# A change to a kernel

A Trainium2 kernel in Tile. Each change is traced through the code before it is run; then its result is given, and at the end why.

## The inputs

From the reference program:

~~~python
D_MODEL = 1024
BATCH = 1
SEQ = 1024
DEPTH = 1
NSA_HEADS = 8
NSA_KV_GROUPS = 2
NSA_HPG = NSA_HEADS // NSA_KV_GROUPS
NSA_HEAD_DIM = 64
N_NSA_BRANCH = 3
CMP_LEN = 32
CMP_STRIDE = 16
CMP_HIDDEN = 128
SLC_LEN = 64
SLC_TOPK = 16
WINDOW = 512
Q_BLOCK = 128
FORCE_SCORE = 1.0e4
GLA_HEADS = 4
GLA_DK = 64
GLA_DV = 128
GLA_GATE_RANK = 16
GLA_GATE_TAU = 16.0
GLA_CHUNK = 64
ROPE_THETA = 500000.0
ROPE_DIM = NSA_HEAD_DIM // 4
D_FF = (8 * D_MODEL + 3 * 256 - 1) // (3 * 256) * 256
EPS = 1e-6
NEG_INF = -1e30
NSA_Q_COLS = NSA_HEADS * NSA_HEAD_DIM
NSA_KV_COLS = N_NSA_BRANCH * 2 * NSA_KV_GROUPS * NSA_HEAD_DIM
NSA_GATE_COLS = NSA_HEADS * N_NSA_BRANCH
GLA_QK_COLS = GLA_HEADS * GLA_DK
GLA_V_COLS = GLA_HEADS * GLA_DV
MERGE_COLS = 2 * D_MODEL
IN_COLS = NSA_Q_COLS + NSA_KV_COLS + NSA_GATE_COLS + 2 * GLA_QK_COLS + 2 * GLA_V_COLS + GLA_GATE_RANK + MERGE_COLS
kernel_name = 'hybrid_nsa_gla_gated_merge_block'
_drawn_inputs = setup_inputs
def setup_inputs(seed: int = 0) -> dict:
    key = jax.random.key(seed)
    ks = jax.random.split(key, 20)
    L = DEPTH
    def nrm(k, shape, scale):
        return jax.random.normal(k, shape, jnp.float32) * scale
    flat_blk = CMP_LEN * NSA_HEAD_DIM
    return {
        'x': nrm(ks[0], (BATCH, SEQ, D_MODEL), 1.0),
        'norm_mix': 1.0 + nrm(ks[1], (L, D_MODEL), 0.02),
        'w_in': nrm(ks[2], (L, D_MODEL, IN_COLS), D_MODEL ** -0.5),
        'cmp_pe_k': nrm(ks[3], (L, CMP_LEN, NSA_HEAD_DIM), 0.1),
        'cmp_pe_v': nrm(ks[4], (L, CMP_LEN, NSA_HEAD_DIM), 0.1),
        'cmp_k_w1': nrm(ks[5], (L, flat_blk, CMP_HIDDEN), flat_blk ** -0.5),
        'cmp_k_w2': nrm(ks[6], (L, CMP_HIDDEN, NSA_HEAD_DIM), CMP_HIDDEN ** -0.5),
        'cmp_v_w1': nrm(ks[7], (L, flat_blk, CMP_HIDDEN), flat_blk ** -0.5),
        'cmp_v_w2': nrm(ks[8], (L, CMP_HIDDEN, NSA_HEAD_DIM), CMP_HIDDEN ** -0.5),
        'gla_gate_w2': nrm(ks[9], (L, GLA_GATE_RANK, GLA_QK_COLS), GLA_GATE_RANK ** -0.5),
        'gla_gate_b': nrm(ks[10], (L, GLA_QK_COLS), 0.1),
        'gla_norm': 1.0 + nrm(ks[11], (L, GLA_DV), 0.02),
        'w_up_nsa': nrm(ks[12], (L, NSA_Q_COLS, D_MODEL), NSA_Q_COLS ** -0.5),
        'w_up_gla': nrm(ks[13], (L, GLA_V_COLS, D_MODEL), GLA_V_COLS ** -0.5),
        'w_out': nrm(ks[14], (L, D_MODEL, D_MODEL), D_MODEL ** -0.5),
        'norm_ffn': 1.0 + nrm(ks[15], (L, D_MODEL), 0.02),
        'w_ffn_gate': nrm(ks[16], (L, D_MODEL, D_FF), D_MODEL ** -0.5),
        'w_ffn_up': nrm(ks[17], (L, D_MODEL, D_FF), D_MODEL ** -0.5),
        'w_ffn_down': nrm(ks[18], (L, D_FF, D_MODEL), D_FF ** -0.5),
        'norm_final': 1.0 + nrm(ks[19], (D_MODEL,), 0.02),
    }
def setup_inputs(seed=0):
    import zlib
    import numpy as np
    out = dict(_drawn_inputs(seed))
    spreads = {}
    factors = {'norm_mix': 3.578,
     'cmp_pe_k': 8.0,
     'cmp_pe_v': 20.92,
     'gla_gate_b': 3.536,
     'gla_norm': 7.603,
     'norm_ffn': 11.771,
     'norm_final': 8.021}
    for name, (base, spread) in spreads.items():
        noise = np.random.default_rng([zlib.crc32(name.encode()), seed]).standard_normal(out[name].shape)
        drawn = base * np.exp(spread * noise) if base else spread * noise
        out[name] = jnp.asarray(drawn.astype(out[name].dtype))
    for name, factor in factors.items():
        out[name] = (out[name] * factor).astype(out[name].dtype)
    return out
~~~

## The kernel

This version passes the check below. Parts that the changes do not touch are left out, as marked.

~~~python
from collections import deque
from contextlib import ExitStack
import numpy as np
import concourse.bass as bass
import concourse.tile as tile
from concourse import mybir
from concourse._compat import with_exitstack
F32 = mybir.dt.float32
F32R = mybir.dt.float32r
BF = mybir.dt.bfloat16
U8 = mybir.dt.uint8
AF = mybir.ActivationFunctionType
OP = mybir.AluOpType
AX = mybir.AxisListType.X
T, D, DFF = 1024, 1024, 2816
NK, NB, NF, NM = D // 128, T // 128, DFF // 128, D // 128
# ... lines 17 to 21 left out
EPS = 1e-6
NEG = -1e30
ROPE_THETA, ROPE_DIM = 500000.0, 16
NP, MH = NF // 2, NM // 2
# ... lines 26 to 31 left out
def constants():
    c = np.zeros((128, NCONST), np.float32)
    r = np.arange(128)[:, None]
    j = np.arange(128)[None, :]
    c[:, CI:CI + 128] = r == j
    c[:, CTRI:CTRI + 128] = (r <= j) / 16.0
    n = np.arange(64)[None, None, :]
    t = np.arange(NB)[None, :, None] * 128 + np.arange(128)[:, None, None]
    ok = (n * CSTRIDE + CLEN - 1 <= t) & (n < NCMP)
    c[:, CCMP:CCMP + 512] = np.where(ok, 0.0, NEG).reshape(128, 512)
    c[:, CMUL:CMUL + 64] = ok[:, 0]
    for i, h in enumerate(LEVELS):
        q = np.arange(64)[None, :]
        c[:, CLEV + 64 * i:CLEV + 64 * (i + 1)] = (r // (2 * h) == q // h) & (r % (2 * h) < h)
    late, edge = np.where(j <= r, 0.0, NEG), np.where(j > r, 0.0, NEG)
    c[:, CMS:CMS + 512] = halves(np.concatenate([np.zeros((128, 896)), late], 1))
    c[:, CMW:CMW + 320] = halves(np.concatenate([edge, np.zeros((128, 384)), late], 1))
    return c
def halves(m):
    bits = np.ascontiguousarray(m, np.float32).view(np.uint32) >> 16
    return (bits[:, 0::2] | (bits[:, 1::2] << 16)).astype(np.uint32).view(np.float32)
def rope_tables():
    half = ROPE_DIM // 2
    inv = np.float32(ROPE_THETA) ** (-np.arange(half, dtype=np.float32) / np.float32(half))
    ang = np.arange(T, dtype=np.float32)[:, None] * inv[None, :].astype(np.float32)
    cos, sin = np.cos(ang).T, np.sin(ang).T
    out = np.zeros((128, 2, T), np.float32)
# ... lines 59 to 65 left out
class Fill:
    def __init__(self):
        self.q, self.credit = deque(), 0.0
    def add(self, items):
# ... lines 70 to 90 left out
class Plan:
    def __init__(self, brs, fill, unit):
        self.fill, self.unit = fill, unit
        self.t, self.free = 0.0, dict(A=0.0, D=0.0, P=0.0)
# ... lines 95 to 117 left out
    def prepare(self):
        u = self.prep.popleft()[:2]
        self.unit(*u)
        t = self.on("D", self.t, 600.0)
# ... lines 122 to 135 left out
    def score(self):
# ... lines 137 to 144 left out
        self.s.pop(0)
        pf = self.p.pop(0) if b.br else 0.0
        m = n if b.br else 4
        t = self.on("D", max(self.t, pf), 65 * m + 1.041 * w * m)
# ... lines 149 to 151 left out
        t = self.on("D", t, 150.0)
        t = max(self.on("D", t, 130 + 0.52 * w if b.br else 330.0), self.on("A", t, 187 + 0.833 * w) if b.br and n == 2 else 0.0)
# ... lines 154 to 162 left out
    def turn(self):
# ... lines 164 to 166 left out
        self.tb.pop(0)
        t = self.on("A", self.t, 50 + 214.0 * n)
        t = self.on("D", t, 68 + 267.0 * n)
# ... lines 170 to 179 left out
    def value(self):
# ... lines 181 to 183 left out
        if last and b.br == 2 and b.j == 1:
            self.o = max(self.on("A", self.t, 478.0), self.on("D", self.t, 550.0)) + LAT
    def run(self):
        ops = dict(T=(self.turn_at, self.turn), S=(self.score_at, self.score), P=(self.value_at, self.value))
        while self.scores or self.turns or self.pend:
# ... lines 189 to 194 left out
            if self.fill.q and self.d <= self.t and nxt[0] > self.t + WAIT:
# ... lines 196 to 198 left out
                if said == "pause":
                    self.d = self.on("D", self.t, 670.0) + LAT
# ... lines 201 to 206 left out
def layer_kernel(ctx, tc, a, outT):
    nc = tc.nc
    V, S, P, PE, SP = nc.vector, nc.scalar, nc.gpsimd, nc.tensor, nc.sync
    cst = ctx.enter_context(tc.tile_pool(name="cst", bufs=1))
# ... lines 211 to 214 left out
    mcst = tc.alloc_tile_pool(name="mcst", bufs=1)
# ... lines 216 to 247 left out
    def mid(nm, dt=F32, shape=(512,)):
        return cur["pool"].tile([128, *shape], dt, name=nm, tag=cur["tag"], bufs=cur["bufs"])
    def small(nm, dt=F32, shape=(256,)):
        return sb.tile([128, *shape], dt, name=nm, tag="e", bufs=NSMALL)
    def tiny(nm, n, bufs=2):
# ... lines 253 to 255 left out
    def hs(hf):
        return slice(512 * hf, 512 * (hf + 1))
# ... lines 258 to 262 left out
    ones = cst.tile([128, 128], F32, name="ones")
    onesr = cst.tile([128, 128], F32R, name="onesr")
# ... lines 265 to 270 left out
    eps = cst.tile([128, 1], F32, name="eps")
# ... lines 272 to 285 left out
    def part(src, wh, wl, eng=None, wf=None, dma=SP.dma_start):
# ... lines 287 to 290 left out
        (eng or V).tensor_tensor(wl, wf, f(wh), OP.subtract)
# ... lines 292 to 296 left out
    def half_parts(wf, n):
# ... lines 298 to 301 left out
        P.tensor_tensor(tl, wf, f(th), OP.subtract)
# ... lines 303 to 306 left out
        PE.matmul(ps, wh, xh, start=first, stop=False)
        PE.matmul(ps, wh, xl, start=False, stop=False)
        PE.matmul(ps, wl, xh, start=False, stop=last)
    def dense(jobs, two=True, per=1, ready=None):
        w, out = dict(ready or {}), []
        todo = deque((n, o) for n, job in enumerate(jobs) for o in range(0, job[0].shape[1], 4) if (n, o) not in w)
        raw = deque()
        def fetch():
            if todo:
                n, o = todo.popleft()
# ... lines 317 to 339 left out
    def products(getw, bank, xh, xl, w0, evac, fine=False):
        st, out, n = {}, [], len(xh)
        def at(k, i):
            if k + i == 0:
                st["p"] = bank()
            wh, wl = getw(w0 + k)
            w, x = ((wh, xh[k]), (wh, xl[k]), (wl, xh[k]))[i]
            PE.matmul(st["p"], w, x, start=k + i == 0, stop=k == n - 1 and i == 2)
            if k == n - 1 and i == 2:
                evac(st["p"])
# ... lines 350 to 356 left out
    def rms_sums(parts, st):
        for i, blocks in enumerate(parts):
            for b, blk in enumerate(blocks):
                PE.matmul(st[:, b:b + 1], blk, ones[:, 0:1], start=i + b == 0,
                          stop=i == len(parts) - 1 and b == len(blocks) - 1)
    def rms_root(st, n, denom, r, tmp=None):
        v, q = [t[:, :n] for t in tmp or (tiny("nv", 32), tiny("nq", 32))]
        S.activation(q, st[:, :n], AF.Ln, scale=1.0 / denom, bias=eps)
        V.tensor_scalar(v, st[:, :n], -0.5 / denom, -0.5 * EPS, op0=OP.mult, op1=OP.add)
        S.activation(q, q, AF.Exp, scale=-0.5)
        V.tensor_mul(v, v, q)
        V.tensor_mul(v, v, q)
        V.scalar_tensor_tensor(r, v, 1.5, q, op0=OP.add, op1=OP.mult)
    def diagonals(r):
        n, part, out = r.shape[1], r, []
        for i in range(2):
            q = sb.tile([128, 4], F32R, name="rq", bufs=4)[:, :n]
            V.tensor_copy(q, part)
            dg = mid("dg", F32R, (4, 128))[:, :n, :]
            V.tensor_tensor(dg, ident[:, None, :].to_broadcast([128, n, 128]),
                            f(q)[:, :, None].to_broadcast([128, n, 128]), OP.mult)
# ... lines 378 to 382 left out
    def spread(dg, ps):
        for i, t in enumerate(dg):
            PE.matmul(ps, onesr, t, start=i == 0, stop=i == 1)
# ... lines 386 to 390 left out
    def log_sigmoid(out, z, before=None):
# ... lines 392 to 394 left out
        S.activation(out, out, AF.Exp, scale=-1.0)
        S.activation(out, out, AF.Ln, bias=1.0)
        V.scalar_tensor_tensor(out, z, 0.0, out, op0=OP.min, op1=OP.subtract)
    S.dma_start(gains, a["gains"])
    V.memset(ones, 1.0)
    V.memset(eps, EPS)
    V.tensor_copy(onesr, ones)
    V.tensor_scalar(meanr, ones, -1.0 / GDV, None, op0=OP.mult)
# ... lines 403 to 409 left out
    rbc = cst.tile([128, 1024], F32, name="rbc")
# ... lines 411 to 414 left out
    for k in range(NK):
        if k % 2 == 0:
            wh2, wl2 = big("w0h", F32R, (2, 512)), big("w0l", F32R, (2, 512))
        xf, wf = big("xf"), mid("ws")[:, :384]
        th, tl = row("hh", F32R), row("hl", F32R)
        wh, wl = wh2[:, k % 2, :384], wl2[:, k % 2, :384]
        with tc.high_priority():
            load(xf[:, hs(0)], a["xT"][:, k, hs(0)])
            load(wf, a["w_s"][:, k, :])
            load(xf[:, hs(1)], a["xT"][:, k, hs(1)])
            for hf in range(2):
                x, hi = xf[:, hs(hf)], th[:, hs(hf)]
                S.activation(hi, x, AF.Copy, scale=gains[:, 0, k:k + 1])
# ... lines 428 to 431 left out
                V.scalar_tensor_tensor(tl[:, hs(hf)], x, gains[:, 0, k:k + 1], f(hi), op0=OP.mult, op1=OP.subtract)
                if hf == 0:
                    if k < 2:
                        V.tensor_tensor(wl, wf, f(wh), OP.subtract)
                    else:
                        tc.keep_in_program_order(P.tensor_tensor(wl, wf, f(wh), OP.subtract))
# ... lines 438 to 440 left out
        S.activation(ssq if k == 0 else xf, xf, AF.Square)
# ... lines 442 to 449 left out
    hhf = [[t[:, hs(hf)] for t in hh] for hf in range(2)]
    hlf = [[t[:, hs(hf)] for t in hl] for hf in range(2)]
    qg = [big(f"qg{i}", shape=(2, 512)) for i in range(2)]
    kg = [big(f"kg{i}", shape=(2, 512)) for i in range(2)]
    def scaled(dst, ps, hf, s=None):
        if s is None:
            V.tensor_mul(dst, ps, rbc[:, hs(hf)])
        else:
            V.scalar_tensor_tensor(dst, ps, s, rbc[:, hs(hf)], op0=OP.mult, op1=OP.mult)
# ... lines 459 to 464 left out
        for hf in range(2):
# ... lines 466 to 474 left out
    for hf in range(2):
        tc.keep_in_program_order(S.activation(ssh[:, hs(hf)], ssq[:, hs(hf)], AF.Copy))
        V.tensor_tensor(ssl[:, hs(hf)], ssq[:, hs(hf)], f(ssh[:, hs(hf)]), OP.subtract)
    def first_roots():
        for h, sp in enumerate((ps_o(), ps_d())):
            PE.matmul(sp, onesr, ssh[:, hs(h)], start=True, stop=False)
            PE.matmul(sp, onesr, ssl[:, hs(h)], start=False, stop=True)
            rms_root(sp, 512, float(D), rbc[:, hs(h)], [mid("nv"), mid("nq")])
# ... lines 483 to 485 left out
    def root_turned():
        load(rtd, rbc[0:1, :])
# ... lines 488 to 500 left out
    def compress_job(kv):
# ... lines 502 to 510 left out
        def evac(p, hf):
            if hf == 0:
                d["s"] = [big("kst") for _ in range(NG)]
            for g in range(NG):
                r = slice(64 * g, 64 * g + 64)
                t, bc = d["s"][g], rbc[r, hs(hf)]
                V.tensor_mul(t[0:64, hs(hf)], p[r, :], bc)
# ... lines 518 to 521 left out
            if hf == 0:
                b = d["b"] = mid("pb")[:, :128]
                V.tensor_scalar(b, d["w1"][0][:, 0, :], d["pe"][:, 0:1], None, op0=OP.mult)
                for j in range(1, 16):
                    V.scalar_tensor_tensor(b, d["w1"][j // 8][:, j % 8, :], d["pe"][:, j:j + 1], b,
                                           op0=OP.mult, op1=OP.add)
        def hidden(g):
            def fn():
# ... lines 530 to 535 left out
                if g == 1:
                    for h in range(NG):
                        PE.matmul(d["ph"][0:63, bs(h)], ones[:, 0:63], d["b"], start=False, stop=h == NG - 1)
                    x, sg = d["h"], d["e"] = small("hx"), small("hs")
                    V.tensor_copy(x[0:63], d["ph"][0:63, :256])
                    log_sigmoid(sg[0:63], x[0:63])
                    S.activation(sg[0:63], sg[0:63], AF.Exp)
# ... lines 543 to 552 left out
        def second():
# ... lines 554 to 563 left out
            for g in range(NG):
                src = ps[0:64, 64 * g:64 * (g + 1)]
                for o, v in enumerate(vc[g]):
                    r = slice(64 * o, 64 * o + 64)
                    tc.keep_in_program_order(V.tensor_scalar(v, ident, 0.0, None, op0=OP.mult))
                    S.activation(v[r, 0:64], src, AF.Copy)
                    V.tensor_tensor(v[r, 64:128], src, f(v[r, 0:64]), OP.subtract)
# ... lines 571 to 575 left out
    def key_job(br):
        def evac(p, hf):
            if hf == 0:
                ks[br] = [big(f"ks{br}{g}", F32R) for g in range(NG)]
            rc, rs = mid("rc"), mid("rs")
            SP.dma_start(rc, a["rope"][:, 0, hs(hf)])
            SP.dma_start(rs, a["rope"][:, 1, hs(hf)])
            kt, sw = mid("krt"), mid("ksw")
# ... lines 584 to 588 left out
            for g in range(NG):
                r, o = slice(64 * g, 64 * g + 64), slice(64 - 64 * g, 128 - 64 * g)
                k = ks[br][g]
                S.activation(k[r, hs(hf)], kt[r, :], AF.Copy)
                V.tensor_tensor(k[o, hs(hf)], kt[r, :], f(k[r, hs(hf)]), OP.subtract)
        return a["w_t"][6 + br], proj(evac)
    def token_weights(src, ncol, per):
        parts, t = [], {}
        def load(k):
# ... lines 598 to 601 left out
            part(src[:, k, :], wh, wl, wf=mid("wt") if ncol > NA else None)
            parts.append((wh, wl))
        return [(0.0, lambda k=k: [load(k), load(k + 1)]) for k in range(0, NK, 2)], parts
    def token_proj(parts, ncol, evac, after={}):
# ... lines 606 to 619 left out
    fill.add(work[:7] + [(900.0, first_roots), (0.0, load_consts), (0.0, fetches[0])] + work[7:20] + [(0.0, root_turned)] + work[20:48] + h0 + [(0.0, fetches[1])] + work[48:59] + t0
# ... lines 621 to 625 left out
    def evac_a(ps, b, rt):
        V.tensor_scalar(gz[:, b, :], ps[:, 256:280], rt, None, op0=OP.mult)
        V.tensor_scalar(lr[:, b, :], ps[:, 280:296], rt, None, op0=OP.mult)
        hi, lo = vs[b // 2][:, b % 2, :, :64], vs[b // 2][:, b % 2, :, 64:]
        src = ps[:, :256].rearrange("p (a d) -> p a d", a=4)
        S.activation(hi, src, AF.Copy, scale=rt)
        V.scalar_tensor_tensor(lo, src, rt, f(hi), op0=OP.mult, op1=OP.subtract)
    vgd = dr.tile([NB, 128, 512], F32, name="vgd")
    def evac_b(ps, b, rt):
        t = mid("vt")
        S.activation(t, ps, AF.Copy, scale=rt)
# ... lines 637 to 648 left out
    def decay(p):
        z = mid("z")
        lsg[p] = mid("lsg", shape=(2, 256))
# ... lines 652 to 656 left out
    st = [[mcst.tile([128, 256], F32, name=f"st{i}{j}") for j in range(2)] for i in range(2)]
    for i in range(2):
        for j in range(2):
            P.memset(st[i][j], 0.0)
# ... lines 661 to 666 left out
    def gla_prep(c):
# ... lines 668 to 675 left out
        d["v"] = mid("vc")
# ... lines 677 to 685 left out
        for g, n in ((0, 4), (1, NLV - 4)):
            for i in range(4 * g, 4 * g + n):
                h = LEVELS[i]
                v = lv(cum, h)
                P.tensor_tensor(lv(xx[g][:, i - 4 * g], h), v,
                                v[:, :, :, h - 1:h].to_broadcast([128, 2, 64 // h, 2 * h]), OP.subtract)
            S.activation(xx[g][:, :n], xx[g][:, :n], AF.Abs)
            S.activation(xx[g][:, :n], xx[g][:, :n], AF.Exp, scale=-1.0)
            for i in range(4 * g, 4 * g + n):
# ... lines 695 to 700 left out
                P.tensor_tensor(x[:, :, :, :h], x[:, :, :, :h], lv(d["k"], h)[:, :, :, :h], OP.mult)
        if c < NB - 1:
            kd = d["kd"] = small("kd", shape=(2, 128))
            ls = d["ls"] = tiny("ls", 2)
            for j in range(2):
                S.activation(kd[:, j, :], cum[:, j, :], AF.Exp, scale=-1.0, bias=cum[:, j, 127:128])
            S.activation(ls, cum[:, :, 127], AF.Exp)
            V.tensor_mul(kd, kd, d["k"])
        if c:
            S.activation(cum, cum, AF.Exp)
            V.tensor_mul(cum, cum, d["q"])
        d["at"] = mid("at", shape=(2, 2, 128))
# ... lines 713 to 730 left out
    def gla_out(c):
        d = CH[c]
        po = ps_d()
        for hd in range(GH):
            j, o = hd // 2, hd % 2
            if c:
                PE.matmul(po[:, bs(hd)], st[c % 2][j][:, bs(o)], d["cum"][:, j, :], start=True, stop=False)
            PE.matmul(po[:, bs(hd)], d["v"][:, bs(hd)], d["at"][:, j, o, :], start=not c, stop=True)
        ot = mid("ot", shape=(GH, 128))
# ... lines 740 to 750 left out
    def gla_state(c):
# ... lines 752 to 756 left out
        for j in range(2):
            for o in range(2):
                r = slice(64 * o, 64 * o + 64)
                V.scalar_tensor_tensor(st[(c + 1) % 2][j][r, bs(o)], st[c % 2][j][r, bs(o)], d["ls"][r, j:j + 1],
                                       ps[r, 256 * j + 128 * o:256 * j + 128 * (o + 1)], op0=OP.mult, op1=OP.add)
    after = {2: [lambda: turn_rank(0)], 3: [lambda: decay(0)], 4: [lambda: turn_rank(1)],
             5: [lambda: decay(1), lambda: gla_prep(0)]}
    token_proj(wa, NA, evac_a, after)
    gate = gz
    S.activation(gate, gz, AF.Exp, scale=-1.0)
    V.tensor_scalar(gate, gate, 1.0, None, op0=OP.add)
# ... lines 768 to 797 left out
    def gate_job(j, bank=ps_m, fine=False):
        def evac(p, hf):
            t = mid("zt")
            V.tensor_mul(t, p, rbc[:, hs(hf)])
            SP.dma_start(zd[j, :, hs(hf)], t)
# ... lines 803 to 806 left out
    fill.add(dense([query_job(0, 0), query_job(0, 1)] + [gate_job(j) for j in range(NGATE)]))
# ... lines 808 to 813 left out
    def r_job(h):
        def evac(p, hf):
            t, e = TZ[h, hf][:, 1, :], mid("ze")
            V.tensor_mul(t, p, rbc[:, hs(hf)])
            log_sigmoid(e, t)
            S.activation(e, e, AF.Exp)
            P.tensor_tensor(t, t, e, OP.mult)
            gated_in.add((h, hf))
        return a["w_t"][12 + h], proj(evac)
    def squares(h, hf):
        tz, sq = prob("tz", shape=(2, 512)), mid("sq")
        TZ[h, hf] = tz
        SP.dma_start(tz[:, 0, :], obd[:, h, hs(hf)])
        qh, ql = mid("qh", F32R), mid("ql", F32R)
        S.activation(sq, tz[:, 0, :], AF.Square)
        S.activation(qh, sq, AF.Copy)
        P.tensor_tensor(ql, sq, f(qh), OP.subtract)
        return tz, qh, ql
    fill.add(dense([r_job(0), r_job(1), r_job(2), query_job(1, 0), r_job(3), query_job(1, 1)]))
    pieces = [(h, hf) for h in range(GH) for hf in range(2)]
    ahead = [squares(*pieces[0])]
    for n, (h, hf) in enumerate(pieces):
        if n + 1 < len(pieces):
            ahead.append(squares(*pieces[n + 1]))
        while (h, hf) not in gated_in:
            fill.run(648)
        fill.run(2600)
        tz, *parts = ahead.pop(0)
# ... lines 842 to 844 left out
        nv, nq = mid("nv"), mid("nq")
        S.activation(nq, ps, AF.Ln, scale=-1.0, bias=eps)
        S.activation(nq, nq, AF.Exp, scale=-0.5)
        S.activation(nv, nq, AF.Square, scale=float(np.sqrt(0.5)))
        V.scalar_tensor_tensor(nv, ps, EPS, nv, op0=OP.subtract, op1=OP.mult)
        V.scalar_tensor_tensor(nq, nv, 1.5, nq, op0=OP.add, op1=OP.mult)
        t = tz[:, 0, :]
        V.scalar_tensor_tensor(t, t, ggain, nq, op0=OP.mult, op1=OP.mult)
        V.tensor_mul(t, t, tz[:, 1, :])
        SP.dma_start(ob2[:, h, hs(hf)], t)
# ... lines 855 to 868 left out
    fill.add(gates[:LATE])
# ... lines 870 to 872 left out
    def unit(g, i):
# ... lines 874 to 886 left out
        qq = mid("qq", shape=(2, 2, 128))
# ... lines 888 to 894 left out
        P.tensor_tensor(both[:, :, 1], qq, f(both[:, :, 0]), OP.subtract)
        d["gt"] = gate[:, i, 12 * g:12 * g + 12].rearrange("p (h b) -> p b h", b=3)
    class Branch:
# ... lines 898 to 911 left out
        def cmp_scores(self):
# ... lines 913 to 922 left out
            for h in range(4):
                S.activation(p[:, h, :], s[:, h, :], AF.Exp, bias=nm[:, h:h + 1], accum_out=z[:, h:h + 1])
# ... lines 925 to 937 left out
        def masked(self, p, s, w, nm):
            m = masks[1] if self.br == 2 and self.i >= 4 else masks[0][:, 1024 - w:]
            V.tensor_tensor_reduce(out=p, in0=s, in1=m, scale=-1.0, scalar=3.0e38, op0=OP.add, op1=OP.min, accum_out=nm)
        def weigh(self, pars, ps, z):
# ... lines 942 to 944 left out
            for i, par in reversed(list(enumerate(pars))):
                p, ri, gi = ps[i], r[:, i:i + 1], UN[self.g, self.i]["gt"][:, self.br, h + i:h + i + 1]
                self.p[par] = p
                if par:
                    V.tensor_mul(ri, ri, gi)
                    S.activation(p, p, AF.Copy, scale=ri)
                else:
                    V.tensor_scalar(p, p, ri, gi, op0=OP.mult, op1=OP.mult)
        def pair_scores(self):
# ... lines 954 to 961 left out
            for par in range(2):
                S.activation(p[:, par, :], p[:, par, :], AF.Exp, scale=-1.0, bias=nm[:, par:par + 1],
                             accum_out=z[:, par:par + 1])
            self.weigh((0, 1), [p[:, 0, :], p[:, 1, :]], z)
        def head_scores(self, par):
# ... lines 967 to 973 left out
            S.activation(p, p, AF.Exp, scale=-1.0, bias=nm, accum_out=z)
# ... lines 975 to 980 left out
        def turned(self, pt, c):
            th, tl = mid("pth", F32R), mid("ptl", F32R)
            S.activation(th[:, :c], pt[:, :c], AF.Copy)
            V.tensor_tensor(tl[:, :c], pt[:, :c], f(th[:, :c]), OP.subtract)
# ... lines 985 to 1015 left out
        def finish(self):
# ... lines 1017 to 1021 left out
            fo, end = mid("fo"), (g, i) == units[-1]
            S.activation(fo[0:64, :], po[64:128, :], AF.Copy)
            if not end:
                t = mid("fp")
                tc.keep_in_program_order(V.tensor_copy(t[0:64, :], po[0:64, :]))
                po = t
            for par in range(2):
                (V if end else P).tensor_tensor(
                    oa[g][hf][64 * par:64 * par + 64, :, bs(i % 4)],
                    po[0:64, :].rearrange("p (j r q) -> p j r q", j=2, r=2)[:, :, par, :],
                    fo[0:64, :].rearrange("p (j r q) -> p j r q", j=2, r=2)[:, :, par, :], OP.add)
# ... lines 1033 to 1036 left out
    def up_job(m):
        def make(getw):
            def evac(p, hf):
                t = mid("zt")
                S.activation(t, p, AF.Copy)
                SP.dma_start(ud[m, :, hs(hf)], t)
            out = []
            for hf in range(2):
                out += products(getw, ps_fill, [t[:, hs(hf)] for t in obh], [t[:, hs(hf)] for t in obl], 0,
# ... lines 1046 to 1049 left out
    fill.add([(0.0, lambda hf=hf: load_ob(hf, 0)) for hf in range(2)])
    def load_ob(hf, hp):
        for h in (2 * hp, 2 * hp + 1):
# ... lines 1053 to 1055 left out
            th, tl, t = obh[h][:, hs(hf)], obl[h][:, hs(hf)], row("obf", shape=(512,)) if hp else mid("obf")
            SP.dma_start(t, ob2[:, h, hs(hf)])
            S.activation(th, t, AF.Copy)
            P.tensor_tensor(tl, t, f(th), OP.subtract)
# ... lines 1060 to 1063 left out
        fill.add(ups[:n] + [(0.0, lambda: early.update({(0, o): half_weights(a["w_up"][0], o) for o in (0, 4)}))] + ups[n:])
        return "load"
    fill.add(gates[LATE:] + [(0.0, lambda hf=hf: load_ob(hf, 1)) for hf in range(2)])
# ... lines 1067 to 1069 left out
    for g in range(NG):
        for j in range(2):
            th, tl = big("oah", F32R), big("oal", F32R)
            for hf in range(2):
                if g:
                    S.activation(th[:, hs(hf)], oa[g][hf][:, j, :], AF.Copy)
                else:
                    P.tensor_copy(th[:, hs(hf)], oa[g][hf][:, j, :])
                (V if g else P).tensor_tensor(tl[:, hs(hf)], oa[g][hf][:, j, :], f(th[:, hs(hf)]), OP.subtract)
# ... lines 1079 to 1082 left out
    def fetch():
        if halves:
            m, hf = halves.popleft()
            t = big("zz", shape=(2, 512))
            SP.dma_start(t, zd.rearrange("(a m) p t -> m p a t", a=2)[m][:, :, hs(hf)])
# ... lines 1088 to 1098 left out
    def let_merged():
        if merged:
            m, hf = merged.pop()
            r = raw[m]
            if hf == 0:
                t = mg[m] = row("mg", F32R, (2, 512))
                tc.keep_in_program_order(S.activation(t[:, 0, :], r[:, 0, :], AF.Copy))
                V.tensor_tensor(t[:, 1, :], r[:, 0, :], f(t[:, 0, :]), OP.subtract)
            elif m < MH:
                V.tensor_sub(r[:, 0, :], r[:, 1, :], r[:, 0, :])
    def merge_job(m):
        def make(getw):
            out, ps = [], {}
            for hf in range(2):
                def keep_ps(p, hf=hf):
                    ps[hf] = p
                def evac(p, hf=hf):
                    zz, u = fetched.pop((m, hf))
# ... lines 1117 to 1122 left out
                    if m in UP:
                        P.tensor_tensor(zb, u[:, hs(hf)], zb, OP.mult)
# ... lines 1125 to 1131 left out
                if m not in UP:
                    out += products(getw, ps_m, [t[:, hs(hf)] for t in obh], [t[:, hs(hf)] for t in obl], 0, keep_ps)
                out += products(getw, ps_m, [t[:, hs(hf)] for t in oah], [t[:, hs(hf)] for t in oal], 0 if m in UP else 4, evac)
# ... lines 1135 to 1140 left out
    def prep_first(i):
        wh = wpool.tile([128, 512], F32R, name="wh", bufs=3)
        wl = wpool.tile([128, 512], F32R, name="wl", bufs=3)
        wf = first_wf.pop(i)
        S.activation(wh, wf, AF.Copy)
        P.tensor_tensor(wl, wf, f(wh), OP.subtract)
# ... lines 1147 to 1150 left out
    fill.add(work)
# ... lines 1152 to 1154 left out
    fa = tc.alloc_tile_pool(name="fa", bufs=1, reuse_waits="tile")
    cur.update(pool=fa, tag="t", bufs=23)
# ... lines 1157 to 1159 left out
    def load_x(m, hf):
        t = XN[m, hf] = mid("xn")
        SP.dma_start(t, a["xT"][:, m, hs(hf)])
    def split(src, th, tl, eng):
        S.activation(th, src, AF.Copy)
        eng.tensor_tensor(tl, src, f(th), OP.subtract)
    def two_parts(t):
        h, l = mid("sqh", F32R), mid("sql", F32R)
        tc.keep_in_program_order(S.activation(h, t, AF.Copy))
        tc.keep_in_program_order(P.tensor_tensor(l, t, f(h), OP.subtract))
        return h, l
    def total(st, parts, r):
        for i, t in enumerate(parts):
            PE.matmul(st, onesr, t, start=i == 0, stop=i == 1)
        rms_root(st, 512, float(D), r, [mid("nv"), mid("nq")])
    XB = {}
    class Pair:
# ... lines 1177 to 1179 left out
        def loads(self):
            self.raw = {}
            def one(i, o):
                t = self.raw[f"{i + 1}{o + 1}"] = fa.tile([128, 512], F32, name="wr", tag="wr", bufs=NWR)
# ... lines 1184 to 1188 left out
        def sums(self, nm):
            r = self.raw
            if nm not in r:
                x, y = dict(S1=("21", "22"), S2=("S1", "11"), S3=("21", "11"), S4=("12", "S2"))[nm]
                x, y = self.sums(x), self.sums(y)
                t = r[nm] = fa.tile([128, 512], F32, name="ws", tag="ws", bufs=4)
                V.tensor_tensor(t, x, y, OP.add if nm == "S1" else OP.subtract)
            return r[nm]
        def prep(self, step, eng=P):
            t = self.sums(step[0])
# ... lines 1199 to 1202 left out
        def product(self, nm, x, bank, first, after):
            wh, wl = self.w.pop(nm)
# ... lines 1205 to 1212 left out
        def copy(self, nm, bank):
            t = self.s[nm] = mid("sc")
            S.activation(t, self.ps[bank], AF.Copy)
            let_go()
        def after(self, what):
            s, ps = self.s, self.ps
            if what == "21":
                let_go()
            if what.startswith("copy"):
                self.copy(what[4], what[5])
            if what == "11":
                V.tensor_add(s["1"], ps.pop("B"), s["1"])
                self.done(self.p, "11", s.pop("1"), None)
            elif what == "copy3A":
                P.tensor_tensor(s["3"], s["3"], s.pop("5"), OP.add)
                self.done(self.p, "22", s.pop("3"), None)
            elif what == "12":
                V.tensor_add(s["2"], ps.pop("C"), s["2"])
                self.done(self.p, "12", s.pop("2"), None)
            elif what == "21":
                self.done(self.p, "21", None, ps.pop("A"))
    SEVEN = (("11", "11", "A", True, "copy1A"), ("12", "21", "B", True, "11"), ("S2", "T2", "A", False, "copy2A"),
             ("S1", "T1", "C", True, "copy5C"), ("S3", "T3", "A", False, "copy3A"), ("S4", "22", "C", False, "12"),
             ("22", "T4", "A", False, "21"))
    actd = [[dr.tile([128, 512], F32, name="actd") for _ in range(7)] for _ in range(NP)]
    G, U = {}, {}
    def columns(blk):
        return rbc[:, hs(int(blk[1]) - 1)]
    waiting = None
    def gated(p, blk, t, ps):
        if waiting is not None:
            waiting.append((gated, p, blk, t, ps))
            return
        if t is None:
            t = mid("g")
            V.tensor_mul(t, ps, columns(blk))
        else:
            V.tensor_mul(t, t, columns(blk))
        G[p, blk] = t
        held.append((t, columns(blk)))
    held = deque()
    def let_go():
        while held:
            t, c = held.popleft()
            tc.keep_in_program_order(S.activation(t, t, AF.Silu))
            tc.keep_in_program_order(P.tensor_tensor(t, t, c, OP.mult))
    def raised(p, blk, t, ps):
        if waiting is not None:
            waiting.append((raised, p, blk, t, ps))
            return
        let_go()
        g = G.pop((p, blk))
        if t is None:
            t = g
        V.tensor_mul(t, g, t if ps is None else ps)
        U[blk] = t
        d, dma = actd[p], (S if p == NP - 1 else SP).dma_start
        if blk in ("11", "21", "22"):
            dma(d[dict([("11", 0), ("21", 1), ("22", 5)])[blk]], t)
        if "11" in U and "12" in U:
            t1 = U["T1"] = mid("t1")
            V.tensor_sub(t1, U["12"], U.pop("11"))
            dma(d[3], t1)
        if "22" in U and "T1" in U and "T2" not in U:
            t2 = U["T2"] = mid("t2")
            V.tensor_sub(t2, U["22"], U["T1"])
            dma(d[2], t2)
        if "22" in U and "12" in U:
            t3 = U.pop("12")
            P.tensor_tensor(t3, U.pop("22"), t3, OP.subtract)
            dma(d[4], t3)
        if "21" in U and "T2" in U:
            t4 = mid("t4")
            P.tensor_tensor(t4, U.pop("21"), U["T2"], OP.subtract)
            dma(d[6], t4)
            U.clear()
# ... lines 1289 to 1295 stand in the diff
    class Out:
        N = (("11", "11", "A"), ("12", "21", "B"), ("S2", "T2", "A"), ("S1", "T1", "B"), ("S3", "T3", "A"),
             ("S4", "22", "B"), ("22", "T4", "A"))
        TO = ("11", "11", "12", "22", "22", "12", "21")
        def __init__(self):
            self.raw, self.w, self.x, self.ps = {}, {}, {}, {}
            for k in range(MH):
                self.x["11", k], self.x["21", k] = mg[k], mg[MH + k]
                self.raw_x(k)
        def raw_x(self, k):
            self.x["T1", k, "r"], self.x["T3", k, "r"] = raw[k][:, 0, :], raw[k][:, 1, :]
            self.x["T4", k, "r"], self.x["22", k, "r"] = raw[MH + k][:, 0, :], raw[MH + k][:, 1, :]
        def load(self, nm, m):
            t = self.raw[nm, m] = fa.tile([128, 512], F32, name="wr", tag="wr", bufs=NWR)
            i, o = int(nm[0]) - 1, int(nm[1]) - 1
            SP.dma_start(t, a["w_out"][MH * i + m][:, 4 * o:4 * o + 4, :].rearrange("p a b -> p (a b)"))
        def sums(self, m, late):
            r = self.raw
            if late == 0:
                t = r["S1", m] = r.pop(("22", m))
                V.tensor_add(t, t, r["21", m])
                t = r["S2", m] = fa.tile([128, 512], F32, name="ws", tag="ws", bufs=4)
                V.tensor_sub(t, r["S1", m], r["11", m])
            elif late == 1:
                t = r["S3", m] = r.pop(("21", m))
                V.tensor_sub(t, r.pop(("11", m)), t)
            else:
                t = r["S4", m] = r.pop(("12", m))
                V.tensor_sub(t, t, r.pop(("S2", m)))
        def prep(self, i):
            nm, m = self.N[i // MH][0], i % MH
            if i in first_w:
                self.w[i] = first_w.pop(i)
# ... lines 1329 to 1331 left out
            split(first_wf.pop(i) if i in first_wf else self.raw[nm, m] if i < 3 * MH else self.raw.pop((nm, m)), wh, wl, P)
            self.w[i] = wh, wl
        def product(self, i):
# ... lines 1335 to 1340 left out
            wh, wl = self.w.pop(i)
# ... lines 1342 to 1351 left out
        def sub_t2(self, k):
            t = self.x["T2", k, "r"] = mid("t2")
            V.tensor_sub(t, self.x["22", k, "r"], self.x["T1", k, "r"])
        def sub_t3(self, k):
            V.tensor_sub(self.x["T3", k, "r"], self.x["22", k, "r"], self.x["T3", k, "r"])
        def sub_t4(self, k):
            V.tensor_sub(self.x["T4", k, "r"], self.x["T4", k, "r"], self.x["T2", k, "r"])
        def block(self, nm, k, eng):
            t = self.x[nm, k] = fa.tile([128, 2, 512], F32R, name="xo", **XTAG[nm])
            split(self.x[nm, k, "r"], t[:, 0, :], t[:, 1, :], eng)
    XTAG = dict(T2=dict(tag="xT3", bufs=MH), T1=dict(tag="xb", bufs=8), T3=dict(tag="xb", bufs=8),
                **{"22": dict(tag="xT3", bufs=MH)}, T4=dict(tag="xb", bufs=8))
    def kept_sum(m, hf):
        t = XN[m, hf]
        sq = mid("sacc")
        S.dma_start(x1d[hf][m], t)
        S.activation(sq, t, AF.Square)
        SQ[m, hf] = sq
    SQ = {}
    def add_sum(m, hf):
        sq = SQ.pop((m, hf))
# ... lines 1373 to 1376 left out
    def gained(m, hf):
        t = XN[m, hf]
        S.activation(t, t, AF.Copy, scale=gains[:, 1, m:m + 1])
    FROM = {"11": (1, 1), "21": (0, 1), "22": (0, 0), "12": (1, 0)}
    def raw_row(nm, k):
        h, hf = FROM[nm]
        return XN[MH * h + k, hf]
    def ffn_block(nm, k, src, eng):
        if nm in ("T1", "T3"):
            b = fa.tile([128, 2, 512], F32R, name="xt", tag="xb", bufs=8)
        elif nm == "T4":
            b = fa.tile([128, 2, 512], F32R, name="xt", tag="xT3", bufs=MH)
        else:
            b = row("xt", F32R, (2, 512))
        XB[nm, k] = b
        split(raw_row(src, k), b[:, 0, :], b[:, 1, :], eng)
    def ffn_sub(nm, k):
        g = gains[:, 1, MH + k:MH + k + 1]
        r11, r12, r21, r22 = [raw_row(n, k) for n in ("11", "12", "21", "22")]
        if nm == "T1":
            V.scalar_tensor_tensor(r11, r12, g, r11, op0=OP.mult, op1=OP.subtract)
        elif nm == "T3":
            V.scalar_tensor_tensor(r12, r12, g, r22, op0=OP.mult, op1=OP.subtract)
        elif nm == "T2":
            V.tensor_sub(r22, r22, r11)
# ... lines 1402 to 1415 stand in the diff
        late, waiting = waiting, None
        for fn, *args in late:
            fn(*args)
    NOUT, JOBS = 7 * MH, {}
    def do(i, fn, *args):
        JOBS.setdefault(i, []).append((fn, args))
    O = Out()
    for k in range(MH):
        for n in range(7):
            do(MH * n + k + 1, O.plus, MH * n + k)
        do(k // 2, O.sub_t2, k)
        do(2 + k, O.sub_t3, k)
        do(2 + k, O.block, "T2", k, P)
        do((0, 2, 7, 8)[k], O.block, "T1", k, V)
        do(8 + k, O.block, "T3", k, P)
        do(13 + k, O.sub_t4, k)
        do(13 + k, O.block, "22", k, V)
        do(17 + k, O.block, "T4", k, P)
        do((3, 4, 7, 8)[k], O.sums, k, 0)
        do((5, 6, 9, 10)[k], O.sums, k, 1)
        do((8, 9, 11, 12)[k], O.sums, k, 2)
        for nm, at in (("22", 5), ("11", 17), ("21", 21)):
            h, hf = FROM[nm]
            m = MH * h + k
            do(at + k + 1, kept_sum, m, hf)
            do(at + k + 2, add_sum, m, hf)
            do(at + k + 3, gained, m, hf)
        do(12 + k, ffn_block, "22", k, "22", P)
        do(21 + k, ffn_block, "11", k, "11", V)
        do(25 + k, ffn_block, "21", k, "21", P)
        do(26 + k, kept_sum, MH + k, 0)
# ... lines 1447 to 1465 stand in the diff
    LD += [(nm, m) for m in range(MH) for nm in ("21", "22")]
    for n, x in enumerate(LD):
        do(-1 if n < 5 else (n - 5) // 2, O.load, *x)
    for m in range(MH):
        do(4 + m, load_x, m, 1)
        do(8 + m, load_x, MH + m, 1)
        do(12 + m, load_x, MH + m, 0)
        do(16 + m, O.load, "22", m)
    parts_of = [(q, i, o) for q in pairs[:EARLY] for i, o in ((0, 0), (0, 1))]
    first = [q.loads() for q in pairs[:EARLY]]
    for n, fn in enumerate([first[q][j] for j0 in (0, 2) for q in range(EARLY) for j in (j0, j0 + 1)]):
        do(20 + n, fn)
    for _ in range(EARLY):
        loads.popleft()
    def prepare(i):
        if i < NOUT:
            O.prep(i)
        elif i < NOUT + len(todo):
            q, s = todo[i - NOUT]
# ... lines 1485 to 1490 stand in the diff
    order = ExitStack()
    order.enter_context(tc.manual_schedule(engines={mybir.EngineType.DVE}))
    jobs(-1)
    for i in range(2):
        prepare(i)
    for i in range(NOUT + len(todo)):
        if i == NOUT + 7 * EARLY:
            order.close()
        if i == NOUT - 2 + 2 * EARLY:
            loads.popleft().load()
        if i < NOUT:
            O.product(i)
        else:
# ... lines 1504 to 1509 stand in the diff
    rows.release()
    fb = tc.alloc_tile_pool(name="fb", bufs=1, side="right", reuse_waits="tile")
    x1, wd, split_w = {}, {}, {}
    begun_sums = {}
# ... lines 1514 to 1521 stand in the diff
        xv = x1[blk, mp][:, c]
        V.tensor_add(xv, xv, ps[:, c])
    def square(blk, mp, n, add=True, c=slice(0, 512)):
        sq = mid("sq")
        S.activation(sq[:, c], x1[blk, mp][:, c], AF.Square)
        if add and sums[n]:
            V.tensor_add(sums[n][0], sums[n][0], sq)
        else:
            sums[n].append(sq)
    def store(blk, mp, hf, c=slice(0, 512), late=False):
        m = mp + (MH if blk[0] == "2" else 0)
        xv, at = x1[blk, mp][:, c], slice(512 * hf + c.start, 512 * hf + c.stop)
        ins = V.scalar_tensor_tensor(xv, xv, gains[:, 2, m:m + 1], rbc[:, at], op0=OP.mult, op1=OP.mult)
        if late:
            tc.keep_in_program_order(ins)
        (S if c.start and mp % 2 else SP).dma_start(outT[:, m, 512 - 1024 * hf + at.start:512 - 1024 * hf + at.stop], xv)
    room = fb.tile([128, 512], F32, name="wd", tag="wd21", bufs=NP)
    def load_wd(nm, p):
# ... lines 1540 to 1543 left out
    def load_x1(blk, mp):
        t = x1[blk, mp] = mid("x1")
        m, hf = mp + (MH if blk[0] == "2" else 0), int(blk[1]) - 1
        SP.dma_start(t, x1d[1 - hf][m])
    def weight(n, p):
        if n == 0 and p < 3:
            t = fa.tile([128, 512], F32, name="wr", tag="wr", bufs=NWR)
# ... lines 1551 to 1553 left out
        if n in (1, 4):
            w12 = fa.tile([128, 512], F32, name="wr", tag="wr", bufs=NWR)
# ... lines 1556 to 1562 left out
        if n == 4:
            s3 = wd.pop(("21", p))
# ... lines 1565 to 1571 left out
        wh, wl = split_w[p] = [fb.tile([128, 512], F32R, name="wd", tag="wd" + nm, bufs=NP) for nm in ("21", "11")]
        split(weight(6, p), wh, wl, eng)
    kept = {}
    def operands(n, p, h=None):
        if h == 1:
            return *split_w[p], *[t[:, H[1]] for t in kept[p]]
        ar = fa.tile([128, 512], F32, name="ar", tag="wr", bufs=NWR)
        SP.dma_start(ar, actd[p][n])
        nm, tag, bufs = ("xk", "xT3", MH) if h == 0 and p < ALL + MH else ("xb", "xb", 8)
        x = fa.tile([128, 2, 512], F32R, name=nm, tag=tag, bufs=bufs)
        xh, xl = x[:, 0, :], x[:, 1, :]
        if h is None:
            wh = wpool.tile([128, 512], F32R, name="wh", bufs=3)
            wl = wpool.tile([128, 512], F32R, name="wl", bufs=3)
            split(weight(n, p), wh, wl, P)
        else:
            if p not in split_w:
                both_halves(p, P)
            wh, wl = split_w[p]
# ... lines 1591 to 1598 stand in the diff
        S.activation(h, t, AF.Copy)
        P.tensor_tensor(l, t, f(h), OP.subtract)
        sums[1][:] = [h, l]
    def roots(n, c=slice(0, 512)):
        w = c.stop - c.start
        begun = (n, c.start) in begun_sums
        st = begun_sums.pop((n, c.start)) if begun else ps_m()[:, :w]
        for i, t in list(enumerate(sums[n]))[begun:]:
            PE.matmul(st, minusr if n else minus, t[:, c], start=i == 0, stop=i == len(sums[n]) - 1)
        v, q = [fa.tile([128, 512], F32, name="nv", tag="ws", bufs=4)[:, :w] for _ in range(2)]
        S.activation(q, st, AF.Ln, scale=-1.0 / D, bias=eps)
        S.activation(q, q, AF.Exp, scale=-0.5)
        S.activation(v, q, AF.Square, scale=float(np.sqrt(0.5 / D)))
        V.scalar_tensor_tensor(v, st, D * EPS, v, op0=OP.subtract, op1=OP.mult)
        V.scalar_tensor_tensor(rbc[:, 512 * n + c.start:512 * n + c.stop], v, 1.5, q, op0=OP.add, op1=OP.mult)
    ALL = 4
    BANK = "ABABABA"
    OUT = ("11", "11", "12", "22", "22", "12", "21")
    todo = [(n, p) for n in range(7) for p in range(NP if n < 6 else ALL)]
    todo += [(6, p, h) for h in range(2) for p in range(ALL, NP)]
    ready, ps = deque(), {}
    at = {}
    def when(i, fn, *args):
        at.setdefault(i, []).append(lambda: fn(*args))
# ... lines 1623 to 1630 left out
    def finish_half(i, h):
# ... lines 1632 to 1635 left out
        when(i + 2, sums[0].__delitem__, slice(1, None))
# ... lines 1637 to 1639 left out
    with tc.manual_schedule(engines={mybir.EngineType.SP}):
        for i in range(3):
            ready.append(operands(*todo[i]))
# ... lines 1643 to 1646 left out
        for i, (n, p, *h) in enumerate(todo):
# ... lines 1648 to 1653 left out
            for _ in range(2 if n == 6 and p in (2, 3) and not h else 1):
                if asked < len(todo):
                    ready.append(operands(*todo[asked]))
# ... lines 1657 to 1662 left out
            for fn in at.pop(i, ()):
# ... lines 1664 to 1688 left out
    fa.release()
    fb.release()
    wpool.release()
def layout(inp):
    g = {k: np.asarray(v) for k, v in inp.items()}
    w = g["w_in"][0]
    cuts = np.cumsum([0, 512, 768, 24, 256, 256, 512, 16, 512, 2048])
    q, kv, gn, qg, kg, vg, lr, r, gm = [w[:, cuts[i]:cuts[i + 1]] for i in range(9)]
    kvb = [kv[:, 128 * i:128 * (i + 1)] for i in range(6)]
    def ktile(m, c=128):
        k, n = m.shape
        return np.ascontiguousarray(m.reshape(k // 128, 128, n // c, c).transpose(2, 1, 0, 3))
    def cols(v):
        return np.ascontiguousarray(v.reshape(NK, 128).T)
    o = {}
    o["xT"] = np.ascontiguousarray(g["x"][0].T.reshape(NK, 128, T).transpose(1, 0, 2))
    o["gains"] = np.ascontiguousarray(np.stack(
        [cols(g["norm_mix"][0]), cols(g["norm_ffn"][0]), cols(g["norm_final"])], 1))
    o["gla_norm"] = np.ascontiguousarray(g["gla_norm"][0][:, None])
    o["w_t"] = ktile(np.concatenate([qg, kg, kvb[0], kvb[1], kvb[2], kvb[4], q, r, gm], 1))
    o["w_s"] = ktile(np.concatenate([qg, kg[:, :128]], 1), 384)[0]
    o["w_a"] = ktile(np.concatenate([kvb[3], kvb[5], gn, lr], 1), NA)[0]
    o["w_b"] = ktile(vg, 512)[0]
    o["gla_w2b"] = np.concatenate([g["gla_gate_w2"][0], g["gla_gate_b"][0][None, :]], 0)
    o["cmp_w1"] = np.stack([g[k][0].reshape(16, 128, 128).transpose(1, 0, 2) for k in ("cmp_k_w1", "cmp_v_w1")])
    o["cmp_w2"] = np.stack([np.concatenate([g[k][0]] * 2, 1) for k in ("cmp_k_w2", "cmp_v_w2")])
    o["cmp_pe"] = np.stack([g[k][0].reshape(16, 128).T for k in ("cmp_pe_k", "cmp_pe_v")])
    o["w_up"] = np.concatenate([ktile(g["w_up_gla"][0]), ktile(g["w_up_nsa"][0])], 2)
# ... lines 1717 to 1719 left out
    o["w_down"] = np.ascontiguousarray(g["w_ffn_down"][0].reshape(NP, 2, 128, 2, 512).transpose(0, 1, 3, 2, 4))
    o["consts"] = constants()
    o["rope"] = rope_tables()
    return {k: np.ascontiguousarray(v) for k, v in o.items()}
def kernel(**inputs):
# ... lines 1725 to 1735 left out
    return np.ascontiguousarray(y.transpose(2, 1, 0).reshape(1, T, D))
~~~

## The check

Each version is built for the chip and then run in the instruction-level simulator with its race detector on. The run must end, and the outputs must be finite and agree with the reference within bounds. A version can fail by a data race, a semaphore race, a deadlock, NaN or inf, wrong values, a read of memory that it has not written, or a refusal by the build. The simulator fills memory that was never written with NaN and refuses most reads of bytes that still belong to an earlier tile. Tile gives a tile its slot at its first write; tiles of one tag take their slots in the order in which the code first writes them, while other ready work may be reordered; a deadlock over slots is found when the kernel is built. The race detector takes semaphore waits and drains, with what follows from them, as order. Queue order serves between TensorE's matmuls and transposes, except in the row-tile case below; on another engine it does not order a compute instruction's write after an earlier compute instruction's read, whatever the distance. It also counts as data races, when nothing orders them, two engines on one PSUM bank and 32-partition quadrant, reads included; two matmuls from different row tiles of one tiling mode into one bank and quadrant; and two Pool instructions in which different Q7 cores both read or both write the same 16 partitions, the cores being counted from each operand's start partition. A wait on an engine's compute instruction covers its earlier compute instructions. Most reads of SBUF or PSUM bytes last written under another tensor's name are refused, padding included.

## Change 1, to the kernel above

~~~diff
--- before.py
+++ after.py
@@ -1289,7 +1289,7 @@
     pairs = []
     for p in range(NP):
         pairs += [Pair(a["w_gate"], p, gated), Pair(a["w_upf"], p, raised)]
-    EARLY = 3
+    EARLY = 4
     todo = [(q, s) for q in pairs[:EARLY] for s in SEVEN[:2]]
     todo += [(q, s) for q in pairs[:EARLY] for s in SEVEN[2:]] + [(q, s) for q in pairs[EARLY:] for s in SEVEN]
     loads = deque(pairs)
@@ -1402,14 +1402,23 @@
         else:
             V.tensor_sub(r21, r21, r22)
     half_sums, roots_at = {}, {}
+    minus = fa.tile([128, 128], F32, name="minus", tag="minus", bufs=1)
+    minusr = fa.tile([128, 128], F32R, name="minusr", tag="minusr", bufs=1)
+    V.tensor_scalar(minus, ones, -1.0, None, op0=OP.mult)
+    V.tensor_copy(minusr, minus)
     def sum_parts(hf):
         half_sums[hf] = two_parts(sacc[hf])
     def sum_total(hf):
         roots_at[hf] = ps_m()
         for i, t in enumerate(half_sums.pop(hf)):
-            PE.matmul(roots_at[hf], onesr, t, start=i == 0, stop=i == 1)
+            PE.matmul(roots_at[hf], minusr, t, start=i == 0, stop=i == 1)
     def sum_root(hf):
-        rms_root(roots_at.pop(hf), 512, float(D), rbc[:, hs(1 - hf)], [mid("nv"), mid("nq")])
+        st, v, q = roots_at.pop(hf), mid("nv"), mid("nq")
+        S.activation(q, st, AF.Ln, scale=-1.0 / D, bias=eps)
+        S.activation(q, q, AF.Exp, scale=-0.5)
+        S.activation(v, q, AF.Square, scale=float(np.sqrt(0.5 / D)))
+        V.scalar_tensor_tensor(v, st, D * EPS, v, op0=OP.subtract, op1=OP.mult)
+        V.scalar_tensor_tensor(rbc[:, hs(1 - hf)], v, 1.5, q, op0=OP.add, op1=OP.mult)
     waiting = []
     def let_in():
         nonlocal waiting
@@ -1447,19 +1456,19 @@
         do(26 + k, ffn_sub, "T1", k)
         do(27 + k, add_sum, MH + k, 0)
         do(28 + k, ffn_sub, "T3", k)
-        do(28 + k, ffn_sub, "T2", k)
-        do(29 + k, ffn_block, "T2", k, "22", P)
-        do(31 + k, ffn_block, "T1", k, "11", V)
-        do(32 + k, ffn_block, "T3", k, "12", P)
-        do(32 + k, ffn_sub, "T4", k)
-        do(34 + k, ffn_block, "T4", k, "21", V)
+        do(29 + k, ffn_sub, "T2", k)
+        do(30 + k, ffn_block, "T2", k, "22", P)
+        do(32 + k, ffn_block, "T1", k, "11", V)
+        do(34 + k, ffn_block, "T3", k, "12", P)
+        do(33 + k, ffn_sub, "T4", k)
+        do(36 + k, ffn_block, "T4", k, "21", V)
     do(27, sum_parts, 1)
-    do(29, sum_total, 1)
-    do(30, sum_root, 1)
+    do(28, sum_total, 1)
+    do(29, sum_root, 1)
     do(31, sum_parts, 0)
     do(32, sum_total, 0)
     do(33, sum_root, 0)
-    do(34, let_in)
+    do(35, let_in)
     for m in range(MH):
         do(-1, load_x, m, 0)
     LD = [("11", m) for m in range(3, MH)] + [("12", m) for m in range(MH)] + [("11", m) for m in range(3)]
@@ -1485,6 +1494,11 @@
             if s is SEVEN[0] and i > NOUT + 2 * EARLY and loads:
                 loads.popleft().load()
             q.prep(s, P)
+    def add_ahead(i):
+        if NOUT <= i < NOUT + len(todo):
+            q, s = todo[i - NOUT]
+            if s[0][0] == "S":
+                q.sums(s[0])
     def jobs(i):
         for fn, args in JOBS.pop(i, ()):
             fn(*args)
@@ -1504,6 +1518,8 @@
             q, s = todo[i - NOUT]
             q.product(*s)
         prepare(i + 2)
+        if i < NOUT + 7 * EARLY:
+            add_ahead(i + 4)
         if NOUT <= i < NOUT + len(todo) - 1:
             q.after(s[4])
         jobs(i)
@@ -1514,8 +1530,6 @@
     def first_sum(c):
         st = begun_sums[0, c.start] = ps_m()[:, :c.stop - c.start]
         PE.matmul(st, minus, sums[0][0][:, c], start=True, stop=False)
-    minus = fa.tile([128, 128], F32, name="minus", tag="minus", bufs=1)
-    V.tensor_scalar(minus, ones, -1.0, None, op0=OP.mult)
     sums = [[], []]
     H = [slice(0, 320), slice(320, 512)]
     def plus(blk, mp, ps, c=slice(0, 512)):
@@ -1591,8 +1605,6 @@
             kept[p] = xh, xl
         split(ar, xh, xl, V)
         return (wh, wl, xh, xl) if h is None else (wh, wl, xh[:, H[0]], xl[:, H[0]])
-    minusr = fa.tile([128, 128], F32R, name="minusr", tag="minusr", bufs=1)
-    V.tensor_copy(minusr, minus)
     def second_parts():
         t = sums[1][0]
         h, l = [fa.tile([128, 512], F32R, name="sqh", tag="ws", bufs=4) for _ in range(2)]
~~~

### Trace

1. The hunks, in the order of the diff.
   - `EARLY` goes from 3 to 4. It sets the order of `todo`, the early loads on tag `wr`, the end of the manual DVE order and the first `loads.popleft().load()`.
   - `minus` and `minusr` are made earlier, in the same pool `fa` and under the same tags.
   - `sum_total` uses `minusr`. `sum_root` uses a new chain on a `ps_m()` bank, two `mid` tiles and `rbc`.
   - The job numbers of the `ffn_sub` and `ffn_block` calls move, as do those of `sum_total(1)`, `sum_root(1)` and `let_in` (34 to 35).
   - `add_ahead` is new. It calls `q.sums` for item i+4, on tag `ws` with 4 buffers.
   - The old places of `minus` and `minusr` are removed.

2. `minus` and `minusr`. `V.tensor_scalar(minus, ones, -1.0, ...)` and `V.tensor_copy(minusr, minus)` now stand ahead of `sum_total`, `first_sum` and `roots`, which are the readers. Both are written under their own names before any read. Tags and sizes are unchanged, so the space of `fa` does not grow. Closed.

3. Is the new `sum_root` right? The bank holds -s, with s the sum of squares. `Ln(scale=-1.0 / D, bias=eps)` gives ln(s/D + eps), and `Exp` at -0.5 gives q. `Square` with scale sqrt(0.5/D) gives 0.5 q²/D. Then `(st - D*EPS) * v` is -0.5(s/D + eps)q², and `(v + 1.5) * q` is a Newton step for the reciprocal root. Each V instruction has one PSUM input at most, as the Trainium skill's PSUM page requires. Closed by `op0=OP.add, op1=OP.mult`.

4. Do the moved jobs keep the in-place rows right? For one k: T1 (26+k) reads r12 and writes r11; `kept_sum` (26+k) reads r12 before T3 (28+k) rewrites it. T3 reads r22 before T2 (29+k) rewrites that. T4 (33+k) reads r22 after T2. Blocks follow their sources: T2 30+k, T1 32+k, T3 34+k, T4 36+k.
   With `EARLY` 4 and NOUT = 28, the products of q0 are S2 at 36, S1 at 37, S3 at 38, S4 at 39 and "22" at 40. The last T2 block is at 33, T1 at 35, T3 at 37 and T4 at 39. `jobs(i)` runs after `product(i)`, so each is traced before its product. Closed.

5. Does `add_ahead` find its weights? The 16 loads fall on jobs 20 to 35. The second halves of q0 to q3 are jobs 28-29, 30-31, 32-33 and 34-35. S2 of q0 to q3 is item 36, 41, 46 and 51, so it is added ahead at i = 32, 37, 42 and 47. All of these come later. Pair 4 is loaded at i = 34, and its S2 (item 58) is added ahead at i = 54. No key is missing if the four loads cover the four blocks; the body of `loads` is left out.

6. Slots of `wr`. At i = 34 pair 4's loads precede the last two loads of q3. q0's raw tiles are last needed for its "22" at item 40, prepared at 38, and q1's at 45, prepared at 43. These releases depend on neither of those last two loads, so a wait there appears to resolve. `NWR` is left out, so no total is formed. On `ws`, S1 and S2 come first, then S3 and S4, and the order of first writes is the order of the calls. No cycle is visible in the printed lines.

7. `let_in` at 35. The "12" products of the four early pairs are items 29, 31, 33 and 35, and each calls `after("11")`, which calls `done(self.p, "11", ...)`. In iteration 35 `q.after(s[4])` precedes `jobs(i)`, so all four entries are in `waiting` when `let_in` runs. They are gated p=0, raised p=0, gated p=1 and raised p=1, since `pairs` alternates gate and up.

8. Can two raised pairs be in flight at once? `G` is keyed by `(p, blk)`, but `raised` does `U[blk] = t`, without p. With `EARLY` 3 the early pairs were gate 0, up 0 and gate 1, so only one raised pair was open. With 4, up 1 is also early. At job 35:
   - raised(0, "11") sets `U["11"]` to p=0's tile and sends it to `actd[0][0]`.
   - raised(1, "11") sets `U["11"]` to p=1's tile and sends it to `actd[1][0]`.
   "12" is not yet in `U`, so nothing consumed p=0's tile. It has been replaced.

9. Following q1 (p=0), items 41 to 45. "copy3A" at 43 gives `U["22"]`. "12" at 44 gives `U["12"]`, and `if "11" in U and "12" in U` holds. `V.tensor_sub(t1, U["12"], U.pop("11"))` therefore subtracts p=1's block from p=0's. `actd[0][3]` is wrong, and so are T2 in `actd[0][2]` and T4 in `actd[0][6]`. "21" at 45 meets `U["T2"]` and ends in `U.clear()`.

10. Following q3 (p=1), items 51 to 55. "22" sets `U["22"]`. "12" sets `U["12"]`, but "11" was popped at 44, so no T1 is made. Without T1 there is no T2. The test of "22" and "12" still holds, so T3 goes to `d[4]`, and "22" goes to `d[5]`. "21" goes to `d[1]`, but `"T2" in U` is false, so neither T4 nor the clear happens. For p=1 the writes to `d[3]`, `d[2]` and `d[6]` never happen.
    Up 2 then sets all keys anew, and its "21" replaces the stale one, so the later pairs are right.

11. Are those tiles read? `todo` of the down phase is `(n, p) for n in range(7) for p in range(NP ...)`, with p=1 in every n. `operands(n, p)` does `SP.dma_start(ar, actd[p][n])`. For p=1 and n = 2, 3 and 6 it loads DRAM tiles that no instruction has written. NP = 11 and ALL = 4, so (2,1), (3,1) and (6,1) are all in the list. The printed `raised` holds the only writes to `actd` in view.

12. Which fault comes first? The wrong T1 of p=0 is finite and shows only in the comparison at the end. The read of `actd[1][2]` is of a tile with no writer, on every schedule, and a builder or simulator meets it before any output is compared. If its bytes were let through, they would be NaN fill. A slot cycle or a race is not shown by any printed line. The forecast is a read of never-written memory, with wrong values ranked second.

Verdict before the run: it reads memory that it has not written, or goes out of bounds (chance of passing: 3 in 100).

### Result

The version produced NaN or inf.

~~~text
NonfiniteError: actd_9117 has 65536 nan elements, 100%
~~~

## Trying a fix

Step 8 found it, and steps 10 and 11 give its effect. The 65536 NaN elements of `actd_9117` are one whole 128 by 512 `actd` tile, one of p=1's three unwritten ones. Keeping `EARLY` at 4 requires a separate `U` for each p.

~~~diff
--- before.py
+++ after.py
@@ -1236,5 +1236,5 @@
              ("22", "T4", "A", False, "21"))
     actd = [[dr.tile([128, 512], F32, name="actd") for _ in range(7)] for _ in range(NP)]
-    G, U = {}, {}
+    G, raised_of = {}, [{} for _ in range(NP)]
     def columns(blk):
         return rbc[:, hs(int(blk[1]) - 1)]
@@ -1262,4 +1262,5 @@
             return
         let_go()
+        U = raised_of[p]
         g = G.pop((p, blk))
         if t is None:
~~~

Up pairs 0 and 1 now keep their own "11" until their own "12", so every `actd[p][n]` gets its write, and T1 of p=0 has the right operand. From item 35 to 44 one more tile of tag `t` stays live, but most `xn` rows are then released or nearly so, and 23 slots appear ample. What remains is a fault that the NaN hid: wrong values or a late race in the down phase. Chance of passing: 88 in 100.

The patched version passed the check.

The pass confirms that separate entries per pair remove the NaN and give right values. A deadlock over slots is found at the build, so the pass also shows that the 23 slots of tag `t` suffice for this schedule, but not how many are live at once. The text before the run ended the extra live tile too early: from item 44 to 54 it is p=1's "11", which now waits for its own "12". No run of the patched version on a chip is shown. The patch cures the fault, adds no explicit wait and gives up no part of the change. "requires a separate `U` for each p" is too strong: keys `(p, blk)`, as in `G`, with the clear limited to that pair's keys, or holding up 1's entry back until `U.clear()` would also do.

## Why change 1 failed

The deciding rule is the code's own bookkeeping: a partial result must stay findable as its own pair's until that pair has used it for the last time. The check adds its NaN fill, which made the missing writes visible. Before the change `EARLY = 3` protected these lines, since up 0 was the only early up pair and cleared `U` before up 1 began. A chip would be harmed too: it would load unwritten DRAM, and p=0's T1 mixes two pairs.

The trace in hindsight. The verdict before the run named the right fault, but the check reported it as NaN, not as a read of unwritten memory. Steps 8, 9, 10 (for p=1) and 11 decided it, and step 12 foresaw "NaN fill".

Step 10 is false in 'its "21" replaces the stale one, so the later pairs are right'. Up 2's "12" sets T1 and T2 while p=1's "21" is still in `U`, so the same call makes T4 from the stale "21", writes `d[6]` and clears. Up 2's own "21" is then left over in turn. `d[6]` is wrong for p = 2 to 10, nine pairs. Step 1 is too broad: the `ffn_sub` jobs of T1 and T3 and the `ffn_block` jobs of "22", "11" and "21" keep their numbers.

The wrong T1 of p=0 and the stale "21" are gone from the patched version with the first fault. Steps 5 and 6 leaned on the left-out bodies of `loads` and `load` and on `NWR`; the pass with the same loads settles those doubts for this check.

To carry over. When a change lets more work units be in flight together, check every dictionary or buffer that collects partial results for a key naming the unit, and follow leftovers into later units.
